# A change to a kernel

A Trainium2 kernel in raw Bass. Each change is traced through the code before it is run; then its result is given, and at the end why.

## The inputs

From the reference program:

~~~python
D_MODEL = 1024
BATCH = 1
SEQ = 512
DEPTH = 1
HG_HEADS = 4
HG_KDIM = 128
HG_VDIM = 128
HG_WIDTH = HG_HEADS * HG_KDIM
HG_CHUNK = 64
ATT_GROUPS = ((128, 1), (512, 4), (2048, 16))
ATT_HEADS_PER_GROUP = 4
ATT_HEAD_DIM = 128
N_ATT_HEADS = ATT_HEADS_PER_GROUP * len(ATT_GROUPS)
ATT_QKV_WIDTH = N_ATT_HEADS * ATT_HEAD_DIM
ATT_WIDTH = ATT_HEADS_PER_GROUP * ATT_HEAD_DIM
ATT_BLOCK = 128
ALIBI_MAX = 8.0
COL_WIDTHS = (HG_WIDTH, HG_WIDTH, HG_HEADS * HG_VDIM, HG_HEADS * HG_VDIM,
              ATT_QKV_WIDTH, ATT_QKV_WIDTH, ATT_QKV_WIDTH, D_MODEL, D_MODEL)
IN_COLS = sum(COL_WIDTHS)
D_FF = 2816
CONV_W = 3
N_MOD = 6
EPS = 1e-6
kernel_name = "hybrid_hgrn2_dilated_attn_convffn_adaln"
_drawn_inputs = setup_inputs
def setup_inputs(seed: int = 0) -> dict:
    key = jax.random.key(seed)
    ks = jax.random.split(key, 18)
    nrm = jax.random.normal
    f32 = jnp.float32
    D = D_MODEL
    return {
        "x": nrm(ks[0], (BATCH, SEQ, D), f32),
        "c": nrm(ks[1], (BATCH, D), f32),
        "w_ada": nrm(ks[2], (DEPTH, D, N_MOD * D), f32) * (0.5 * D ** -0.5),
        "b_ada": nrm(ks[3], (DEPTH, N_MOD * D), f32) * 0.01,
        "g_norm_mix": 1.0 + 0.02 * nrm(ks[4], (DEPTH, D), f32),
        "w_in": nrm(ks[5], (DEPTH, D, IN_COLS), f32) * D ** -0.5,
        "lb_logits": 0.1 * nrm(ks[6], (DEPTH + 1, HG_WIDTH), f32),
        "g_hg_norm": 1.0 + 0.02 * nrm(ks[7], (DEPTH, HG_HEADS, HG_VDIM), f32),
        "w_branch_a": nrm(ks[8], (DEPTH, HG_HEADS * HG_VDIM, D), f32) * (HG_HEADS * HG_VDIM) ** -0.5,
        "w_branch_b": nrm(ks[9], (DEPTH, ATT_WIDTH, D), f32) * ATT_WIDTH ** -0.5,
        "w_out": nrm(ks[10], (DEPTH, D, D), f32) * D ** -0.5,
        "g_norm_ffn": 1.0 + 0.02 * nrm(ks[11], (DEPTH, D), f32),
        "w_up": nrm(ks[12], (DEPTH, D, 2 * D_FF), f32) * D ** -0.5,
        "conv_w": nrm(ks[13], (DEPTH, CONV_W, D_FF), f32) * CONV_W ** -0.5,
        "conv_b": 0.01 * nrm(ks[14], (DEPTH, D_FF), f32),
        "w_down": nrm(ks[15], (DEPTH, D_FF, D), f32) * D_FF ** -0.5,
        "g_final": 1.0 + 0.02 * nrm(ks[16], (D,), f32),
    }
def setup_inputs(seed=0):
    import zlib
    import numpy as np
    out = dict(_drawn_inputs(seed))
    spreads = {}
    factors = {'b_ada': 3.143,
     'g_norm_mix': 4.412,
     'lb_logits': 8.0,
     'g_hg_norm': 7.074,
     'g_norm_ffn': 13.767,
     'conv_b': 39.059,
     'g_final': 8.287}
    for name, (base, spread) in spreads.items():
        noise = np.random.default_rng([zlib.crc32(name.encode()), seed]).standard_normal(out[name].shape)
        drawn = base * np.exp(spread * noise) if base else spread * noise
        out[name] = __import__('jax').numpy.asarray(drawn.astype(out[name].dtype))
    for name, factor in factors.items():
        out[name] = (out[name] * factor).astype(out[name].dtype)
    return out
~~~

## The kernel

This version passes the check below. Parts that the changes do not touch are left out, as marked.

~~~python
from contextlib import ExitStack
import numpy as np
import concourse.bass as bass
from concourse import mybir
F32 = mybir.dt.float32
F32R = mybir.dt.float32r
I8 = mybir.dt.int8
ALU = mybir.AluOpType
ACT = mybir.ActivationFunctionType
AX_X = mybir.AxisListType.X
P = 128
D = 1024
S = 512
KT = D // P
TT = S // P
# ... lines 16 to 23 left out
D_FF = 2816
FT = D_FF // P
EPS = 1e-6
# ... lines 27 to 35 left out
U_A = U_GB + 4
U_B = U_A + 2
# ... lines 38 to 44 stand in the diff
LEVELS = 7
SLOT_DIAG = 4
SLOT_DIAG_SUM = 5
SLOT_LEVEL = 6
SLOT_HVT = 6
SLOT_KDT, SLOT_UPD, SLOT_O, SLOT_SS = 13, 14, 15, 16
# ... lines 51 to 57 stand in the diff
    _n = MOD_FIRST + sum(len(v) for v in MOD_UNITS.values())
    MOD_UNITS[_u] = tuple(range(_n, _n + (2 if _u in MOD_TWICE else 1)))
# ... lines 60 to 65 left out
def plan_banks():
    uses, table, turn = [0] * 8, {}, {"gemm": 0, "small": 0, "rows": 0, "start": 0, "mod1": 0, "fourth": 0, "zero": 0, "one": 0, "turn": 0, "out": 0}
# ... lines 68 to 73 left out
        table[name] = (b, uses[b])
# ... lines 75 to 92 left out
    for half in range(2):
        for j in range(KT // 2):
            use(("xT2", half, j), "turn")
    base = list(uses)
# ... lines 97 to 104 stand in the diff
        p, what = divmod(u - U_PAIR, 3)
        return 4 if what == 2 and pair(p)[2] == 1 else 2
    if U_A <= u < U_OUT:
        return 4
    return 2 if u < U_OUT else 0
# ... lines 110 to 144 left out
BANKS = plan_banks()
# ... lines 146 to 153 left out
def layer_kernel(nc, x, c, w_ada, b_ada, g_norm_mix, w_in, lb_logits, g_hg_norm, w_branch_a, w_branch_b, w_out,
                 g_norm_ffn, w_up, conv_w, conv_b, w_down, g_final, out):
    with ExitStack() as ctx:
        BASE = 16512
        def at(name, kb, shape, dt=F32):
            return nc.alloc_sbuf_tensor_at(name, shape, dt, offset=BASE + int(kb * KB))
# ... lines 160 to 171 left out
        part = at("part", 96, [P, 2, 512])
# ... lines 173 to 210 left out
        sgb = at("sgb", 16, [P, KT, S])
        m_hi = at("m_hi", 90, [P, KT, S], F32R)
# ... lines 213 to 228 stand in the diff
        part2 = [at(f"part2_{i}", kb, [P, 256]) for i, kb in enumerate((78, 81.5, 85, 88.5))]
        B_ADA, G_MIX, G_FFN, G_HG, LB, N_VEC = 0, 48, 56, 64, 68, 76
        off = 200.0
        def small(name, cols, rows=P, dt=F32):
# ... lines 233 to 259 left out
        ssq = small("ssq", 12)
        ssp = small("ssp", 16)
# ... lines 262 to 271 left out
        bank = [ctx.enter_context(nc.psum_tensor(f"bank{i}", [P, 512], F32)) for i in range(8)]
        def sem(name):
            return ctx.enter_context(nc.semaphore(name))
        full = [sem(f"bank_full{b}") for b in range(8)]
        free = [sem(f"bank_free{b}") for b in range(8)]
        raw_in = [sem(f"raw_in{i}") for i in range(2)]
        hi_done = sem("hi_done")
# ... lines 279 to 290 stand in the diff
        mod1_done = sem("mod1_done")
        mod2_done = sem("mod2_done")
        part_chain = [sem("part_chain0"), sem("part_chain1")]
        gf_in = sem("gf_in")
# ... lines 295 to 301 left out
        sq_done = sem("sq_done")
        rstd_done = sem("rstd_done")
        xn_done = [sem("xn_act"), sem("xn_dve")]
# ... lines 305 to 311 stand in the diff
        ssq_done = sem("ssq_done")
# ... lines 313 to 325 left out
        mfull_done, mhi_done, mlo_done = sem("mfull_done"), sem("mhi_done"), sem("mlo_done")
# ... lines 327 to 334 stand in the diff
        x2_done, y_done, out_done = sem("x2_done"), sem("y_done"), sem("out_done")
        def claim(eng, name):
            b, n = BANKS[name]
            if n:
                eng.wait_ge(free[b], n)
            return bank[b]
        def filled(ins, name):
            ins.then_inc(full[BANKS[name][0]], 1)
        def ready(eng, name):
            b, n = BANKS[name]
            eng.wait_ge(full[b], n + 1)
            return bank[b]
        def release(ins, name):
            ins.then_inc(free[BANKS[name][0]], 1)
# ... lines 349 to 354 stand in the diff
        def h2_part(half, k):
# ... lines 356 to 358 left out
        def h2_low_count(half, k):
            return sum(h2_low_engine(half, j) == h2_low_engine(half, k) for j in range(k + 1))
        def h2_low_wait(eng, half, k):
            eng.wait_ge(h2_lo_done[half][h2_low_engine(half, k)], h2_low_count(half, k))
# ... lines 363 to 367 left out
        def cols_of(w, c0):
            return w[0][:, bass.ds(c0, 256)].rearrange("(k p) c -> p k c", p=P)
# ... lines 370 to 385 left out
        out_tok = out[0].rearrange("(t p) d -> p t d", p=P)
        block = ctx.enter_context(nc.Block())
        @block.sync
        def _(sp):
            def rows(dst, r0, src, n):
                sp.dma_start(dst[r0:r0 + n, :], src).then_inc(vec_in, 16)
            def load_unit(u, src, slot):
                sp.wait_ge(hi_done, u - 1)
                sp.wait_ge(lo_done, u - 1)
                width = src.shape[2]
                sp.dma_start(raw[slot][:, :].rearrange("p (k c) -> p k c", c=width), src).then_inc(raw_in[slot], 16)
            def gate_row(w):
                src = gates_dram[KT * w:KT * (w + 1), :].rearrange("(a k) p -> a (k p)", a=1)
                sp.dma_start((g1_row, g2_row)[w][:, :], src.broadcast_to([P, D])).then_inc(gate_in[w], 16)
            def group_rows(h):
                sp.dma_start(wg[h % 2][:, :, :], wg_dram[h:h + 1].broadcast_to([P, NG, S])).then_inc(wg_in[h % 2], 16)
            sp.dma_start(c_rows[:, :], c.rearrange("b (k p) -> (b k) p", p=P)).then_inc(c_in, 16)
            for t in range(TT):
                sp.dma_start(x_in[:, t, :], x_tok[:, t, :]).then_inc(x_in_s[t], 16)
            def ada_half(j, half):
# ... lines 406 to 412 stand in the diff
                                 unit_source(u)[:, 2 * j:2 * j + 2, :]).then_inc(share_in[j], 16)
# ... lines 414 to 431 left out
            sp.dma_start(raw[2][:, :].rearrange("p (k c) -> p k c", c=256), unit_source(2)).then_inc(raw_in[0], 16)
            for u in range(U_UP):
                if u >= 3:
                    load_unit(u, unit_source(u), u % 2)
                if u == SLOT_GATES + 4:
                    evacuated(sp, "gates")
                    sp.dma_start(gates_dram, gates[:, :]).then_inc(gates_out, 16)
                    sp.wait_ge(gates_out, 16)
                    ready(sp, ("O", PAIRS - 1, 1))
                    gate_row(0)
                if u == U_B + 2:
# ... lines 443 to 450 stand in the diff
                    sp.wait_ge(wg_out, 16)
                    group_rows(0)
                    ready(sp, ("mod2", max(MOD_UNITS)))
                    group_rows(1)
                if SLOT_BC + 3 < u <= SLOT_BC + 5:
                    h = u - SLOT_BC - 2
                    sp.wait_ge(ybfull_done, h - 1)
                    group_rows(h)
                if u - 1 == MOD_SLOT:
                    ready(sp, ("o", HEADS - 1))
                for n in MOD_UNITS.get(u - 1, ()):
# ... lines 462 to 483 stand in the diff
            def link(ins):
                n_chain[0] += 1
                ins.then_inc(pchain, 1)
                pool.wait_ge(pchain, n_chain[0])
            def select(t, pattern, base, mult, op=ALU.is_ge, fill=0.0):
                link(pool.affine_select(out=t, in_=t, compare_op=op, fill=fill, base=base, pattern=pattern,
# ... lines 490 to 494 left out
            pool.memset(epsc[:, :], EPS).then_inc(consts, 1)
# ... lines 496 to 532 left out
            def low_part(u, slot):
                pool.wait_ge(hi_done, u + 1)
                for i in range(4):
                    cols = slice(512 * i, 512 * i + 512)
                    ins = pool.tensor_tensor(wlo[slot][:, cols], raw[slot][:, cols], whi[slot][:, cols].bitcast(F32),
                                             ALU.subtract)
                ins.then_inc(lo_done, 1)
# ... lines 540 to 572 left out
            low_h2(0, 7)
# ... lines 574 to 603 stand in the diff
        def _(act):
            def high_part(slot, landed):
# ... lines 606 to 614 stand in the diff
                    else:
                        act.wait_ge(out_used, c + 1)
                elif u > 2:
                    ready(act, ("g", u - 2, tiles_of(u - 2) - 1))
                    if u == 3:
                        act.wait_ge(hi_done, 3)
                high_part(u % 2, 16 * (u // 2 + 1))
# ... lines 622 to 739 left out
            def softmax_exp(p):
                g, h0, _ = pair(p)
                for hh in range(2):
                    act.wait_ge(nmax_done, 2 * p + hh + 1)
                    at_ = 0
                    for q in range(TT):
                        n = sum(b[0] == q for b in blocks_of(p)) * P
                        col = (g * TT + q) * HEADS + h0 + hh
# ... lines 748 to 828 left out
            def row_square(c, t):
                cols = slice(512 * c, 512 * c + 512)
                evacuated(act, ("out", c, t))
                act.activation(xn_ffn[:, t, cols], x1[:, t, cols], ACT.Square,
                               accum_out=ssp[:, 4 * t + c:4 * t + c + 1]).then_inc(ssp_done, 1)
            def xn_again(t, cols):
                act.wait_ge(rstd_done, 2 + t)
                act.activation(xn_ffn[:, t, cols], x1[:, t, cols], ACT.Copy,
                               scale=rstd[:, TT + t:TT + t + 1]).then_inc(xn2_done[t], 1)
            def high_pair(half, j):
                k = 2 * j
                act.wait_ge(h2_tmp_done, half * KT // 2 + j + 1)
                act.activation(h_hi[:, k, HALF[half]], h2_part(half, k), ACT.Copy).then_inc(h2_hi_done, 1)
# ... lines 842 to 848 left out
                act.activation(h_hi[:, k, HALF[half]], h2_part(half, k), ACT.Copy).then_inc(h2_hi_done, 1)
            for u in range(U_UP):
                if u >= 2:
                    unit_high(u + 1)
                small_results(u)
                evacuate(u)
            high_part(1, 8 * (U_UP + 2))
# ... lines 856 to 899 stand in the diff
            scaled_out(3, slice(0, 512), y_last[3, 0], 6)
        @block.tensor
        def _(pe):
# ... lines 903 to 935 left out
            def unit_parts(u, slot, width):
                pe.wait_ge(lo_done, u + 1)
                return [w[slot][:, :].rearrange("p (k c) -> p k c", c=width) for w in (whi, wlo)]
            def three_passes(o, lhs, rhs, k, last_k, start=None, skip=False):
                for i, (a, bb) in enumerate(((0, 0), (0, 1), (1, 0))):
                    ins = mm(o, lhs[a], rhs[bb], start=(k == 0 and i == 0) if start is None else start and i == 0,
                             stop=k == last_k and i == 2, skip_group_check=skip)
                return ins
# ... lines 944 to 962 left out
            def first_two_tiles(u, width):
                slot = 2 if u == 2 else u % 2
                hi, lo = (w[slot][:, :].rearrange("p (k c) -> p k c", c=width) for w in (whi, wlo))
# ... lines 966 to 988 left out
            def out_products(u):
                c, kh = divmod(u - U_OUT, 2)
                parts = unit_parts(u, u % 2, 512)
# ... lines 992 to 1039 left out
            def small(u):
# ... lines 1041 to 1097 left out
                for p in range(PAIRS):
# ... lines 1099 to 1123 left out
                    if u == s + 2:
# ... lines 1125 to 1130 left out
                        for hh in range(2):
# ... lines 1132 to 1135 left out
                            for n, (q, k) in enumerate(blocks):
                                first = n == 0 or blocks[n - 1][0] != q
                                last = n == len(blocks) - 1 or blocks[n + 1][0] != q
# ... lines 1139 to 1148 left out
                if u in (SLOT_STAT, SLOT_STAT + 1):
                    name, src = (("mT", nmax), ("sT", ssum))[u - SLOT_STAT]
                    for g in range(NG):
                        b = claim(pe, (name, g))
                        for q in range(TT):
                            col = (g * TT + q) * HEADS
# ... lines 1155 to 1165 left out
            def growing_products(j, u):
# ... lines 1167 to 1170 left out
                parts = [w[u][:, :].rearrange("p (k c) -> p k c", c=256) for w in (whi, wlo)]
# ... lines 1172 to 1219 left out
            def up_tiles(name, half, i):
                parts = unit_parts(2 * i + U_UP + half, half, 256)
# ... lines 1222 to 1225 left out
            def first_values():
                hi, lo = (w[1][:, :].rearrange("p (k c) -> p k c", c=256) for w in (whi, wlo))
                pe.wait_ge(hi_done, U_UP + 2)
                for bk, n in two_banks("val"):
                    pe.wait_ge(free[bk], n)
# ... lines 1231 to 1235 left out
                pe.wait_ge(lo_done, U_UP + 2)
                for t, (bk, _) in enumerate(two_banks("val")):
# ... lines 1238 to 1240 left out
                    ins.then_inc(full[bk], 1)
            parts = unit_parts(U_UP, 0, 256)
            for bk, n in two_banks("gate"):
                pe.wait_ge(free[bk], n)
            for half in range(2):
                for k in range(KT):
                    h2_low_wait(pe, half, k)
                    up_step(two_banks("gate"), parts, k, HALF[half], half == 1)
# ... lines 1249 to 1278 stand in the diff
            def link(ins):
                n_chain[0] += 1
                ins.then_inc(dchain, 1)
                dve.wait_ge(dchain, n_chain[0])
# ... lines 1283 to 1288 left out
            def partial_sums(unit, sums):
# ... lines 1290 to 1301 left out
                tt(sums, sums, unit[:, 1, :], ALU.add).then_inc(part_done, 1)
            def pair_sums(j):
                acc = bank[6][:, :]
                if j:
                    dve.wait_ge(pair_done, j)
                if j >= 2:
# ... lines 1308 to 1314 stand in the diff
                    elif k < KT - 1:
                        link(stt(acc, ada[j][:, k, :], sc, acc, ALU.mult, ALU.add))
                    else:
                        stt(part[:, j % 2, :], ada[j][:, k, :], sc, acc, ALU.mult, ALU.add).then_inc(pair_done, 1)
# ... lines 1319 to 1322 left out
            def modulated(j):
# ... lines 1324 to 1326 left out
                tt(a1[:, cols], b[:, 2:4], weighted_bias[:, cols], ALU.add).then_inc(mod1_done, 1)
                release(tt(mod[:, cols], b[:, 0:2], vec[:, B_ADA + 2 * j:B_ADA + 2 * j + 2], ALU.add), ("mod1", j))
            def low_h(k):
                dve.wait_ge(h_hi_done, k + 1)
                tt(h_lo[:, k, :], h_part(k), h_hi[:, k, :].bitcast(F32), ALU.subtract).then_inc(h_lo_done[k], 1)
            def low_h2(half, k):
                dve.wait_ge(h2_hi_done, half * KT + k + 1)
                tt(h_lo[:, k, HALF[half]], h2_part(half, k), h_hi[:, k, HALF[half]].bitcast(F32),
                   ALU.subtract).then_inc(h2_lo_done[half][0], 1)
# ... lines 1336 to 1362 left out
            def small_results(u):
                if u == SLOT_DIAG:
                    for h in range(HEADS):
                        dve.wait_ge(f_done, h + 1)
                        q, kk, dst = (a[:, h, :].rearrange("p (pr two tok) -> p pr two tok", two=2, tok=P)
# ... lines 1368 to 1701 left out
            for u in range(U_UP):
# ... lines 1703 to 1709 left out
                if u == SLOT_KDT:
# ... lines 1711 to 1713 left out
                    link(ins)
                if u == SLOT_SS + 2:
                    for h in range(HEADS):
# ... lines 1717 to 1756 stand in the diff
        "w_out", "g_norm_ffn", "w_up", "conv_w", "conv_b", "w_down", "g_final"]
# ... lines 1758 to 1772 left out
~~~

## The check

Each version is built for the chip and then run in the instruction-level simulator with its race detector on. The run must end, and the outputs must be finite and agree with the reference within bounds. A version can fail by a data race, a semaphore race, a deadlock, NaN or inf, wrong values, a read of memory that it has not written, or a refusal by the build. The simulator fills memory that was never written with NaN and refuses most reads of bytes that still belong to an earlier tile.

## Change 1, to the kernel above

~~~diff
--- before.py
+++ after.py
@@ -38,7 +38,12 @@
 U_OUT = U_B + 2
 U_UP = U_OUT + 4
 U_DOWN = U_UP + FT
-N_UNITS = U_DOWN + FT // 2
+STEPS = FT // 2
+PRODUCTS = {1: ((0, 1), 0), 5: ((2, 3), 0), 7: ((4, 5), 1), 3: ((4, 5), 0), 4: ((6, 7), 0), 2: ((6, 7), 1), 6: ((0, 1), 1)}
+FIRST, SECOND = (3, 4), ((1, 5, 7), (2, 6))
+SLOTS = 6
+PARTS = ((0, 4), (4, 8), (8, STEPS))
+LAST_ORDER = ((0, 1), (1, 1), (0, 0), (1, 0), (2, 0), (2, 1), (3, 0), (3, 1))
 C_HG, C_AQ = 3 * HW, 4 * HW
 C_AK, C_AV = C_AQ + NG * HW, C_AQ + 2 * NG * HW
 C_GATES = C_AQ + 3 * NG * HW
@@ -51,7 +56,7 @@
 SLOT_STAT = U_PAIR + 3 * PAIRS + 2
 SLOT_BC = SLOT_STAT + 3
 MOD_FIRST = 8
-OUT_HALVES = ((1, 0), (1, 1), (2, 0), (2, 1), (3, 0), (3, 1))
+OUT_HALVES = ((2, 0), (2, 1), (3, 0), (3, 1))
 MOD_SLOT, MOD_TWICE = 17, (19, 20, 22, 23, 26)
 MOD_UNITS = {}
 for _u in range(MOD_SLOT, MOD_SLOT + 11):
@@ -97,8 +102,11 @@
     for i, name in enumerate(("gate0", "gate1", "val0", "val1")):
         table[name] = (i, base[i])
         uses[i] += FT // 2
-    for b in range(8):
-        table[("y", b // 2, b % 2)] = (b, uses[b])
+    for q in (3, 4, 1, 5, 7, 2, 6):
+        for j in range(2):
+            b = PRODUCTS[q][0][j]
+            table[("P", q, j)] = (b, uses[b])
+            uses[b] += 1
     return table
 def tiles_of(u):
     if U_PAIR <= u < U_HG:
@@ -213,16 +221,32 @@
         m_lo = at("m_lo", 32, [P, KT, S], F32R)
         x1 = at("x1", 48, [P, TT, D])
         g1_row = at("g1_row", 72, [P, D])
-        g2_row = at("g2_row", 112, [P, D])
-        gf_row = at("gf_row", 108, [P, D])
+        g2_row = at("g2_row", 44, [P, D])
+        gf_row = at("gf_row", 196, [P, D])
         xn_ffn = at("xn_ffn", 0, [P, TT, D])
         h_tmp2 = [at("h_tmp2a", 116, [P, 2, S]), at("h_tmp2b", 44, [P, 2, S])]
-        act_hi = at("act_hi", 0, [P, FT, S], F32R)
-        act_lo = at("act_lo", 64, [P, FT, S], F32R)
-        conv = at("conv", 44, [P, 2, S])
-        gelu = at("gelu", 116, [P, 2, S])
-        xg = at("xg", 168, [P, TT, D])
+        gated_up = at("gated_up", 44, [P, 2, S])
+        mix_hi = at("mix_hi", 0, [P, 3, STEPS, 256], F32R)
+        mix_lo = at("mix_lo", 64, [P, 3, STEPS, 256], F32R)
+        mix = at("mix", 64, [P, 4, STEPS, 256])
+        mix2_hi = [at(f"mix2_hi{i}", 11 * i, [P, STEPS, 256], F32R) for i in range(2)]
+        mix2_lo = [at(f"mix2_lo{i}", kb, [P, STEPS, 256], F32R) for i, kb in enumerate((97, 33))]
+        mix2 = [mix[:, 3, :, :], at("mix2_1", 33, [P, STEPS, 256])]
+        own_hi = at("own_hi", 200.5, [P, 2, 256], F32R)
+        own_lo = at("own_lo", 202.5, [P, 2, 256], F32R)
+        dn_raw = at("dn_raw", 108, [P, 2048])
+        dn_hi = at("dn_hi", 116, [P, 2, 512], F32R)
+        dn_lo = at("dn_lo", 110, [P, 2, 512], F32R)
+        def three(name, kb, step, dt=F32):
+            return at(name, kb, [P, 3, step], dt)[:, :, 0:512]
+        places = ((120, 136, 512), (128, 152, 512), (126, 150, 2048), (144, 160, 512), (168, 174, 512), (108, 114, 512))
+        sl_raw = [three(f"sl_raw{i}", a, n) for i, (a, _, n) in enumerate(places)]
+        sl_hi = [three(f"sl_hi{i}", b, n, F32R) for i, (_, b, n) in enumerate(places)]
+        sl_lo = [three(f"sl_lo{i}", a, n, F32R) for i, (a, _, n) in enumerate(places)]
+        y_sum = at("y_sum", 180, [P, TT, D])
+        xg = at("xg", 64, [P, TT, D])
         squares = at("squares", 184, [P, TT, D])
+        x2_squares = at("x2_squares", 80, [P, TT, D])
         masks = at("masks", 116, [P, LEVELS, 2, P // 2], I8)
         diag = at("diag", 118, [P, S], I8)
         ada2 = [at(f"ada2_{i}", 16 + 8 * i, [P, KT, 256]) for i in range(2)]
@@ -279,12 +303,18 @@
         share_in = [sem(f"share_in{j}") for j in range(KT // 2)]
         hi_share, lo_share = sem("hi_share"), sem("lo_share")
         lo_done = sem("lo_done")
-        down_used = sem("down_used")
+        own_hi_done, own_lo_done = sem("own_hi_done"), sem("own_lo_done")
+        mix_done, mixhi_done, mixlo_done = sem("mix_done"), sem("mixhi_done"), sem("mixlo_done")
+        mix2hi_done, mix2lo_done = sem("mix2hi_done"), sem("mix2lo_done")
+        dn_diff, dnhi_done, dnlo_done, dn_used = (
+            sem("dn_diff"), sem("dnhi_done"), sem("dnlo_done"), sem("dn_used"))
+        slsum_done, slhi_done, sl_used = sem("slsum_done"), sem("slhi_done"), sem("sl_used")
+        sllo_done = [sem("sllo_pool"), sem("sllo_dve")]
         out_used = sem("out_weights_used")
         x_in_s = [sem(f"x_landed{t}") for t in range(TT)]
         x_again = sem("x_again")
         c_in, vec_in = sem("c_in"), sem("vec_in")
-        ada_in = [[sem(f"ada_in{j}_{half}") for half in range(2)] for j in range(KT // 2)]
+        landings = [sem(f"landings{i}") for i in range(2 * (KT // 2))]
         pair_done = sem("ada_pair_summed")
         ada2_in = [sem(f"ada2_in{i}") for i in range(2)]
         part_done = sem("part_done")
@@ -305,7 +335,6 @@
         xn2_done = [sem(f"xn_ffn_tile{t}") for t in range(TT)]
         h2_tmp_done, h2_hi_done = sem("h2_tmp_done"), sem("h2_hi_done")
         h2_lo_done = [[sem(f"h2_lo_{eng}_half{half}") for eng in ("dve", "pool")] for half in range(2)]
-        mean0_done = sem("mean0_done")
         h_hi_done = sem("h_hi_done")
         h_lo_done = [sem(f"h_lo{k}") for k in range(KT)]
         ssp_done = sem("ssp_done")
@@ -327,8 +356,7 @@
         gp_done = sem("gp_done")
         gates_out = sem("gates_out")
         gate_in = [sem(f"gate_in{w}") for w in range(2)]
-        conv0_done, tap_done, gelu_done, ahi_done, alo_done = (
-            sem("conv0_done"), sem("tap_done"), sem("gelu_done"), sem("ahi_done"), sem("alo_done"))
+        conv0_done, tap_done, gelu_done = sem("conv0_done"), sem("tap_done"), sem("gelu_done")
         xg_done = sem("xg_done")
         root_last = sem("root_last")
         y_last = {(t, half): sem(f"y_tile{t}_half{half}") for t, half in OUT_HALVES}
@@ -349,6 +377,15 @@
         def evacuated(eng, name):
             b, n = BANKS[name]
             eng.wait_ge(free[b], n + 1)
+        def up_over(eng, name, i=STEPS - 1):
+            b, n = BANKS[f"{name}1"]
+            eng.wait_ge(full[b], i + (n + 1))
+        def landed(n):
+            return 32 + sum(32 if m < STEPS else 16 for m in range(n % SLOTS, n + 1, SLOTS))
+        def products_of(n):
+            return SECOND[0] if n < STEPS else SECOND[1]
+        def rows_after(t, half):
+            return LAST_ORDER.index((t, half)) + 1
         def h_part(k):
             return h_tmp[:, k % 4, :]
         HALF = [slice(0, S // 2), slice(S // 2, S)]
@@ -406,7 +443,7 @@
                 ks = slice(4 * half, 4 * half + 4)
                 for i in range(2):
                     sp.dma_start(ada[j][:, ks, 256 * i:256 * i + 256],
-                                 cols_of(w_ada, D * i + 256 * j)[:, ks, :]).then_inc(ada_in[j][half], 16)
+                                 cols_of(w_ada, D * i + 256 * j)[:, ks, :]).then_inc(landings[2 * j + half], 16)
             def first_shares(j):
                 for u in range(2):
                     sp.dma_start(raw[u][:, 512 * j:512 * j + 512].rearrange("p (k c) -> p k c", c=256),
@@ -443,8 +480,6 @@
                     ready(sp, ("g", U_B - 1, 3))
                     sp.wait_ge(yblo_done, HEADS)
                     sp.dma_start(x1[:, :, :], x_tok).then_inc(x_again, 16)
-                    gate_row(1)
-                    sp.dma_start(gf_row[:, :], g_final.rearrange("(a d) -> a d", a=1).broadcast_to([P, D])).then_inc(gf_in, 16)
                 if u == SLOT_BC + 3:
                     sp.wait_ge(crow_done, 1)
                     sp.dma_start(wg_dram, m_row[:, :, :]).then_inc(wg_out, 16)
@@ -462,22 +497,57 @@
                     if n >= MOD_FIRST + 2:
                         sp.wait_ge(part_done, n - MOD_FIRST - 1)
                     sp.dma_start(ada2[n % 2][:, :, :], cols_of(w_ada, 256 * n)).then_inc(ada2_in[n % 2], 16)
-            with sp.Fori(0, FT // 2) as i:
+            def down_rows(i):
+                return w_down[0][bass.ds(i * 256, 256), :].rearrange("(k p) c -> p k c", p=P)
+            def load_down(i):
+                sp.dma_start(dn_raw[:, :].rearrange("p (k c) -> p k c", k=2), down_rows(i)).then_inc(landings[SLOTS], 16)
+            def load_up(i):
                 load_unit(2 * i + U_UP, cols_of(w_up, i * 256), 0)
                 load_unit(2 * i + U_UP + 1, cols_of(w_up, i * 256 + D_FF), 1)
-            def down_rows(i):
-                return w_down[0][bass.ds(i * 256, 256), :].rearrange("(k p) c -> p k c", p=P)
-            with sp.Fori(0, FT // 4) as i:
-                load_unit(2 * i + U_DOWN, down_rows(2 * i), 0)
-                load_unit(2 * i + U_DOWN + 1, down_rows(2 * i + 1), 1)
-            load_unit(N_UNITS - 1, down_rows(FT // 2 - 1), 0)
-            sp.wait_ge(y_done, 1)
-            sp.dma_start(out_tok[:, 0, :], x1[:, 0, :]).then_inc(out_done, 16)
+            def load_slot(n):
+                raw_, got, i = sl_raw[n % SLOTS], landings[n % SLOTS], n % STEPS
+                if n >= SLOTS:
+                    sp.wait_ge(sl_used, n - SLOTS + 1)
+                rows_ = w_down[0][256 * i:256 * i + 256, :].rearrange("(k p) (b c) -> p k b c", p=P, b=2)
+                if n < STEPS:
+                    sp.dma_start(raw_[:, 0:2, :], rows_[:, 1, :, :]).then_inc(got, 16)
+                    sp.dma_start(raw_[:, 2, :], rows_[:, 0, 0, :]).then_inc(got, 16)
+                else:
+                    sp.dma_start(raw_[:, 0:2, :], rows_[:, 0, :, :]).then_inc(got, 16)
+            load_up(0)
+            load_up(1)
+            load_down(0)
+            with sp.Fori(1, STEPS - 1) as i:
+                load_up(i + 1)
+                sp.wait_ge(dn_used, i)
+                load_down(i)
+            sp.wait_ge(lo_done, U_DOWN - 1)
+            load_slot(0)
+            sp.wait_ge(lo_done, U_DOWN)
+            load_slot(1)
+            up_over(sp, "gate")
+            load_slot(2)
+            sp.wait_ge(dn_used, STEPS - 1)
+            load_down(STEPS - 1)
+            up_over(sp, "val")
+            load_slot(3)
+            load_slot(4)
+            sp.wait_ge(own_lo_done, STEPS)
+            sp.wait_ge(mix_done, STEPS)
+            gate_row(1)
+            sp.dma_start(gf_row[:, :], g_final.rearrange("(a d) -> a d", a=1).broadcast_to([P, D])).then_inc(gf_in, 16)
+            b, n = BANKS["P", FIRST[1], 1]
+            sp.wait_ge(full[b], n + 1)
+            for n in range(5, 2 * STEPS):
+                load_slot(n)
+            for t in range(2):
+                sp.wait_ge(y_done, t + 1)
+                sp.dma_start(out_tok[:, t, :], x1[:, t, :]).then_inc(out_done, 16)
             for t, half in OUT_HALVES:
                 cols = slice(512 * half, 512 * half + 512)
                 sp.wait_ge(y_last[t, half], 1)
                 sp.dma_start(out_tok[:, t, cols], x1[:, t, cols]).then_inc(out_done, 16)
-            sp.wait_ge(out_done, 16 * (1 + len(OUT_HALVES)))
+            sp.wait_ge(out_done, 16 * (2 + len(OUT_HALVES)))
         @block.gpsimd
         def _(pool):
             n_chain = [0]
@@ -574,30 +644,49 @@
             for k in range(1, KT, 2):
                 low_h2(1, k)
             low_part(U_UP + 1, 1)
-            with pool.Fori(0, (N_UNITS - U_UP) // 2 - 1) as i:
+            def low_down(i):
+                pool.wait_ge(dnhi_done, i + 1)
+                for b in range(2):
+                    ins = pool.tensor_tensor(dn_lo[:, b, :], dn_raw[:, 512 * (b + 1):512 * (b + 2)],
+                                             dn_hi[:, b, :].bitcast(F32), ALU.subtract)
+                ins.then_inc(dnlo_done, 1)
+            def low_slot(n):
+                s_ = n % SLOTS
+                pool.wait_ge(slhi_done, n + 1)
+                for b in (2, 1) if n < STEPS else (0,):
+                    ins = pool.tensor_tensor(sl_lo[s_][:, b, :], sl_raw[s_][:, b, :], sl_hi[s_][:, b, :].bitcast(F32),
+                                             ALU.subtract)
+                ins.then_inc(sllo_done[0], 1)
+            with pool.Fori(0, STEPS - 1) as i:
                 low_part(2 * i + U_UP + 2, 0)
                 low_part(2 * i + U_UP + 3, 1)
-            low_part(N_UNITS - 1, 0)
+                low_down(i)
+            low_slot(0)
+            low_slot(1)
+            low_down(STEPS - 1)
+            for n in range(2, 2 * STEPS):
+                low_slot(n)
             pool.wait_ge(gf_in, 16)
             def final_weight(t, half):
                 cols = slice(512 * half, 512 * half + 512)
-                pool.wait_ge(x2_done, 2 * t + half + 1)
+                pool.wait_ge(x2_done, rows_after(t, half))
                 pool.tensor_tensor(xg[:, t, cols], x1[:, t, cols], gf_row[:, cols], ALU.mult).then_inc(xg_done, 1)
             def last_root(t):
                 col = slice(2 * TT + t, 2 * TT + t + 1)
-                pool.wait_ge(sq_done, TT + 2 * t + 1)
-                link(pool.tensor_scalar(ssq[:, col], ssp[:, 2 * t:2 * t + 1], 1.0, EPS, ALU.mult, ALU.add))
-                pool.wait_ge(sq_done, TT + 2 * t + 2)
-                link(pool.tensor_tensor(ssq[:, col], ssq[:, col], ssp[:, 2 * t + 1:2 * t + 2], ALU.add))
+                first, last = sorted((0, 1), key=lambda half: rows_after(t, half))
+                pool.wait_ge(sq_done, TT + rows_after(t, first))
+                link(pool.tensor_scalar(ssq[:, col], ssp[:, 2 * t + first:2 * t + first + 1], 1.0, EPS, ALU.mult, ALU.add))
+                pool.wait_ge(sq_done, TT + rows_after(t, last))
+                link(pool.tensor_tensor(ssq[:, col], ssq[:, col], ssp[:, 2 * t + last:2 * t + last + 1], ALU.add))
                 pool.tensor_tensor(rstd[:, col], ssq[:, col], mhalf[:, 0:1], ALU.pow).then_inc(root_last, 1)
+            final_weight(0, 1)
+            final_weight(1, 1)
             final_weight(0, 0)
-            final_weight(0, 1)
             last_root(0)
             final_weight(1, 0)
-            final_weight(1, 1)
             last_root(1)
+            final_weight(2, 0)
             last_root(2)
-            final_weight(2, 0)
             final_weight(3, 0)
             last_root(3)
         @block.scalar
@@ -606,9 +695,7 @@
                 act.wait_ge(raw_in[slot], landed - 16)
                 act.activation(whi[slot][:, :], raw[slot][:, :], ACT.Copy).then_inc(hi_done, 1)
             def unit_high(u):
-                if u > U_DOWN + 1:
-                    act.wait_ge(down_used, u - 1 - U_DOWN)
-                elif u >= U_OUT + 2:
+                if u >= U_OUT + 2:
                     c, kh = divmod(u - 2 - U_OUT, 2)
                     if kh:
                         ready(act, ("out", c, TT - 1))
@@ -856,44 +943,93 @@
             for j in range(KT // 2):
                 high_pair(1, j)
             CW = convc[:, :]
-            with act.Fori(0, FT // 2) as i:
+            def first_tap(i):
                 for t in range(2):
                     bk, n = BANKS[f"gate{t}"]
                     act.wait_ge(full[bk], i + (n + 1))
-                    act.activation(conv[:, t, :], bank[bk][:, :], ACT.Identity,
+                    act.activation(gated_up[:, t, :], bank[bk][:, :], ACT.Identity,
                                    scale=CW[:, bass.ds(2 * i + (2 * FT + t), 1)],
                                    bias=CW[:, bass.ds(2 * i + (3 * FT + t), 1)]).then_inc(conv0_done, 1)
-                high_part(0, 8 * (U_UP + 4) + 16 * i)
+            def gelus(i):
                 for t in range(2):
                     bk, n = BANKS[f"gate{t}"]
                     act.wait_ge(free[bk], i + (n + 1))
-                    act.activation(gelu[:, t, :], conv[:, t, :], ACT.Gelu_apprx_tanh).then_inc(gelu_done, 1)
+                    act.activation(gated_up[:, t, :], gated_up[:, t, :], ACT.Gelu_apprx_tanh).then_inc(gelu_done, 1)
+            def high_down(i):
+                act.wait_ge(dn_diff, i + 1)
+                act.activation(dn_hi[:, :, :], dn_raw[:, 512:1536].rearrange("p (b c) -> p b c", b=2),
+                               ACT.Copy).then_inc(dnhi_done, 1)
+            def high_own(i):
                 for t in range(2):
                     bk, n = BANKS[f"val{t}"]
                     act.wait_ge(free[bk], i + (n + 1))
-                    act.activation(act_hi[:, bass.ds(2 * i + t, 1), :].rearrange("p a s -> p (a s)"), gelu[:, t, :],
-                                   ACT.Copy).then_inc(ahi_done, 1)
+                corners = gated_up[:, :, :].rearrange("p t (j s) -> p (t j) s", j=2)[:, 0:4:3, :]
+                act.activation(own_hi[:, :, :], corners, ACT.Copy).then_inc(own_hi_done, 1)
+            def high_mix(i):
+                act.wait_ge(mix_done, i + 1)
+                act.activation(mix_hi[:, :, bass.ds(i, 1), :].rearrange("p c a s -> p c (a s)"),
+                               mix[:, 0:3, bass.ds(i, 1), :].rearrange("p c a s -> p c (a s)"),
+                               ACT.Copy).then_inc(mixhi_done, 1)
+            def high_slot(n):
+                s_, q = n % SLOTS, len(products_of(n))
+                act.wait_ge(slsum_done, n + 1)
+                act.activation(sl_hi[s_][:, 0:q, :], sl_raw[s_][:, 0:q, :], ACT.Copy).then_inc(slhi_done, 1)
+            def kept_product(q):
+                half = 1 if q == 3 else 0
+                for j in range(2):
+                    b = ready(act, ("P", q, j))
+                    for t in (j, 2 + j):
+                        ins = act.activation(y_sum[:, t, 512 * half:512 * half + 512], b[:, :], ACT.Copy)
+                    release(ins, ("P", q, j))
+            def high_mix2(part):
+                a, b = PARTS[part]
+                act.wait_ge(sl_used, b)
+                for i in range(2):
+                    act.activation(mix2_hi[i][:, a:b, :], mix2[i][:, a:b, :], ACT.Copy).then_inc(mix2hi_done, 1)
+            first_tap(0)
+            with act.Fori(0, STEPS - 1) as i:
+                high_part(0, 8 * (U_UP + 4) + 16 * i)
+                gelus(i)
+                high_down(i)
+                up_over(act, "val", i)
                 high_part(1, 8 * (U_UP + 4) + 16 * i)
-            for u in range(U_DOWN + 2, N_UNITS):
-                unit_high(u)
+                high_own(i)
+                high_mix(i)
+                act.wait_ge(own_lo_done, i + 1)
+                first_tap(i + 1)
+            i = STEPS - 1
+            high_slot(0)
+            gelus(i)
+            high_slot(1)
+            high_down(i)
+            up_over(act, "val")
+            high_slot(2)
+            high_own(i)
+            high_mix(i)
+            for n in range(3, 2 * STEPS):
+                high_slot(n)
+                if n == 3:
+                    kept_product(3)
+                if n == 4:
+                    kept_product(4)
+                if n in (8, 11, 14):
+                    high_mix2((8, 11, 14).index(n))
             def scaled_out(t, cols, landed, weighted):
                 act.wait_ge(xg_done, weighted)
                 act.wait_ge(root_last, t + 1)
                 act.activation(x1[:, t, cols], xg[:, t, cols], ACT.Copy,
                                scale=rstd[:, 2 * TT + t:2 * TT + t + 1]).then_inc(landed, 1)
             def square(t, half):
-                act.wait_ge(x2_done, 2 * t + half + 1)
+                act.wait_ge(x2_done, rows_after(t, half))
                 cols = slice(512 * half, 512 * half + 512)
-                act.activation(squares[:, t, cols], x1[:, t, cols], ACT.Square, scale=D ** -0.5,
+                act.activation(x2_squares[:, t, cols], x1[:, t, cols], ACT.Square, scale=D ** -0.5,
                                accum_out=ssp[:, 2 * t + half:2 * t + half + 1]).then_inc(sq_done, 1)
-            for t, half in ((0, 0), (0, 1), (1, 0)):
+            for t, half in LAST_ORDER[0:4]:
                 square(t, half)
-            scaled_out(0, slice(0, D), y_done, 2)
-            square(1, 1)
+            scaled_out(0, slice(0, D), y_done, 3)
+            scaled_out(1, slice(0, D), y_done, 4)
             square(2, 0)
             square(2, 1)
-            scaled_out(1, slice(0, 512), y_last[1, 0], 3)
-            scaled_out(1, slice(512, D), y_last[1, 1], 4)
             scaled_out(2, slice(0, 512), y_last[2, 0], 5)
             square(3, 0)
             square(3, 1)
@@ -1249,30 +1385,68 @@
                     if half == 0 and k == 6:
                         turned(1)
             first_values()
-            with pe.Fori(0, FT // 2 - 1) as i:
+            def first_down(i, start, stop):
+                pe.wait_ge(own_lo_done, i + 1)
+                pe.wait_ge(dnlo_done, i + 1)
+                for b, q in enumerate(FIRST):
+                    for j in range(2):
+                        o = claim(pe, ("P", q, j)) if start else bank[BANKS["P", q, j][0]]
+                        tok = slice(j * P, (j + 1) * P)
+                        ins = three_passes(o[:, :], [a[:, b, tok] for a in (own_hi, own_lo)], [w[:, b, :] for w in (dn_hi, dn_lo)],
+                                           0, 0 if stop else 1, start=start, skip=True)
+                        if stop:
+                            filled(ins, ("P", q, j))
+                if not stop:
+                    ins.then_inc(dn_used, 1)
+            def up_and_down(i, start):
                 up_tiles("gate", 0, i + 1)
+                first_down(i, start, False)
                 up_tiles("val", 1, i + 1)
-            def down_tiles(i, tiles):
-                u = U_DOWN + i
-                parts = unit_parts(u, u % 2, 1024)
-                pe.wait_ge(alo_done, 2 * i + 2)
-                for t in tiles:
-                    tok = slice(t * P, (t + 1) * P)
-                    for half in range(2):
-                        if i == 0:
-                            claim(pe, ("y", t, half))
-                        for kk in range(2):
-                            k = 2 * i + kk
-                            ins = three_passes(bank[2 * t + half][:, :], [a[:, k, tok] for a in (act_hi, act_lo)],
-                                               [w[:, kk, half * 512:half * 512 + 512] for w in parts], k, FT - 1)
-                        if i == FT // 2 - 1:
-                            filled(ins, ("y", t, half))
+            def slot_product(n, q, j):
+                s_, i, order = n % SLOTS, n % STEPS, products_of(n)
+                b = {1: 2, 5: 1, 7: 0, 2: 0, 6: 1}[q]
+                pe.wait_ge(sllo_done[q in (7, 6)], n + 1)
+                if i == 0:
+                    claim(pe, ("P", q, j))
+                tok = slice(j * P, (j + 1) * P)
+                if n < STEPS:
+                    acts = [a[:, order.index(q), i, tok] for a in (mix_hi, mix_lo)]
+                else:
+                    pe.wait_ge(mix2lo_done, 2 * (1 + [i < last for _, last in PARTS].index(True)))
+                    acts = [a[order.index(q)][:, i, tok] for a in (mix2_hi, mix2_lo)]
+                ins = three_passes(bank[BANKS["P", q, j][0]][:, :], acts, [w[s_][:, b, :] for w in (sl_hi, sl_lo)], i, STEPS - 1,
+                                   skip=True)
+                if i == STEPS - 1:
+                    filled(ins, ("P", q, j))
                 return ins
-            for i in range(FT // 2 - 2):
-                down_tiles(i, range(TT)).then_inc(down_used, 1)
-            for tiles in ((0, 1, 2), (3,)):
-                for i in (FT // 2 - 2, FT // 2 - 1):
-                    down_tiles(i, tiles)
+            up_and_down(0, True)
+            with pe.Fori(1, STEPS - 1) as i:
+                up_and_down(i, False)
+            pe.wait_ge(mixlo_done, STEPS - 1)
+            for n in range(3):
+                for q in (1, 5):
+                    for j in range(2):
+                        slot_product(n, q, j)
+            first_down(STEPS - 1, False, True)
+            for j in range(2):
+                for n in range(3):
+                    ins = slot_product(n, 7, j)
+                    if j:
+                        ins.then_inc(sl_used, 1)
+            for n in range(3, 2 * STEPS - 3):
+                if n == STEPS - 1:
+                    pe.wait_ge(mixlo_done, STEPS)
+                for q in products_of(n):
+                    for j in range(2):
+                        ins = slot_product(n, q, j)
+                        if n == STEPS and (q, j) == (2, 0):
+                            ins.then_inc(sl_used, 1)
+                if n != STEPS - 1:
+                    ins.then_inc(sl_used, 1)
+            for j in range(2):
+                for q in SECOND[1]:
+                    for n in range(2 * STEPS - 3, 2 * STEPS):
+                        slot_product(n, q, j)
         @block.vector
         def _(dve):
             n_chain = [0]
@@ -1308,7 +1482,7 @@
                     ready(dve, ("mod1", j - 2))
                 for k in range(KT):
                     if k % 4 == 0:
-                        dve.wait_ge(ada_in[j][k // 4], 16 * 2)
+                        dve.wait_ge(landings[2 * j + k // 4], 16 * 2)
                     sc = csilu[:, k:k + 1]
                     if k == 0:
                         link(ts(acc, ada[j][:, k, :], sc, None, ALU.mult))
@@ -1717,40 +1891,141 @@
                         dve.wait_ge(rs_done, h + 1)
                         stt(yh[:, h, :], o_sb[:, h, :], vec[:, G_HG + h:G_HG + h + 1], o_rs[:, h, :], ALU.mult, ALU.mult)
             CW = convc[:, :]
-            with dve.Fori(0, FT // 2) as i:
+            def taps(i):
                 for t in range(2):
                     dve.wait_ge(conv0_done, 2 * i + t + 1)
                     bk = BANKS[f"gate{t}"][0]
-                    tt_ = conv[:, t, 1:S]
+                    tt_ = gated_up[:, t, 1:S]
                     stt(tt_, bank[bk][:, 0:S - 1], CW[:, bass.ds(2 * i + (FT + t), 1)], tt_, ALU.mult,
                         ALU.add).then_inc(tap_done, 1)
                     dve.wait_ge(tap_done, 2 * i + t + 1)
-                    tt_ = conv[:, t, 2:S]
+                    tt_ = gated_up[:, t, 2:S]
                     stt(tt_, bank[bk][:, 0:S - 2], CW[:, bass.ds(2 * i + t, 1)], tt_, ALU.mult,
                         ALU.add).then_inc(free[bk], 1)
+            def down_differences(i):
+                dve.wait_ge(landings[SLOTS], 16 * (i + 1) + 32)
+                blocks = dn_raw[:, :].rearrange("p (b c) -> p b c", b=4)
+                tt(blocks[:, 1:3, :], blocks[:, 1:3, :], blocks[:, ::-3, :], ALU.subtract).then_inc(dn_diff, 1)
+            def gate_times_value(i):
                 for t in range(2):
                     bk, n = BANKS[f"val{t}"]
                     dve.wait_ge(full[bk], i + (n + 1))
                     dve.wait_ge(gelu_done, 2 * i + t + 1)
-                    tt(gelu[:, t, :], gelu[:, t, :], bank[bk][:, :], ALU.mult).then_inc(free[bk], 1)
+                    tt(gated_up[:, t, :], gated_up[:, t, :], bank[bk][:, :], ALU.mult).then_inc(free[bk], 1)
+            def up_written(i):
                 for t in range(2):
-                    dve.wait_ge(ahi_done, 2 * i + t + 1)
-                    hi = act_hi[:, bass.ds(2 * i + t, 1), :].rearrange("p a s -> p (a s)")
-                    lo = act_lo[:, bass.ds(2 * i + t, 1), :].rearrange("p a s -> p (a s)")
-                    tt(lo, gelu[:, t, :], hi.bitcast(F32), ALU.subtract).then_inc(alo_done, 1)
+                    bk, n = BANKS[f"val{t}"]
+                    dve.wait_ge(free[bk], i + (n + 1))
+            def mixes(i):
+                (e0, e1), (o0, o1) = ([gated_up[:, t, 256 * j:256 * j + 256] for j in range(2)] for t in range(2))
+                def sums(slots):
+                    return mix[:, slots, bass.ds(i, 1), :].rearrange("p c a s -> p c (a s)")
+                def one(tile):
+                    return tile[:, bass.ds(i, 1), :].rearrange("p a s -> p (a s)")
+                tt(sums(slice(0, 4, 3)), gated_up[:, 0, :].rearrange("p (j s) -> p j s", j=2),
+                   o1.unsqueeze(1).broadcast_to([P, 2, 256]), ALU.add)
+                tt(one(mix[:, 1, :, :]), e0, o0, ALU.add)
+                tt(one(mix[:, 2, :, :]), o0, o1, ALU.subtract)
+                tt(one(mix2[1]), e1, e0, ALU.subtract).then_inc(mix_done, 1)
+            def low_own(i):
+                dve.wait_ge(own_hi_done, i + 1)
+                corners = gated_up[:, :, :].rearrange("p t (j s) -> p (t j) s", j=2)[:, 0:4:3, :]
+                tt(own_lo[:, :, :], corners, own_hi[:, :, :].bitcast(F32), ALU.subtract).then_inc(own_lo_done, 1)
+            def low_mix(i):
+                dve.wait_ge(mixhi_done, i + 1)
+                hi, lo, whole = (a.rearrange("p c a s -> p c (a s)") for a in (
+                    mix_hi[:, :, bass.ds(i, 1), :], mix_lo[:, :, bass.ds(i, 1), :], mix[:, 0:3, bass.ds(i, 1), :]))
+                tt(lo, whole, hi.bitcast(F32), ALU.subtract).then_inc(mixlo_done, 1)
+            def slot_sum(n):
+                s_ = sl_raw[n % SLOTS]
+                dve.wait_ge(landings[n % SLOTS], landed(n))
+                if n < STEPS:
+                    ins = tt(s_[:, 0:3:2, :], s_[:, 0:3:2, :], s_[:, 1:2, :].broadcast_to([P, 2, 512]), ALU.add)
+                else:
+                    ins = tt(s_[:, 1, :], s_[:, 1, :], s_[:, 0, :], ALU.add)
+                ins.then_inc(slsum_done, 1)
+            def low_slot(n):
+                s_, b = n % SLOTS, 0 if n < STEPS else 1
+                dve.wait_ge(slhi_done, n + 1)
+                tt(sl_lo[s_][:, b, :], sl_raw[s_][:, b, :], sl_hi[s_][:, b, :].bitcast(F32),
+                   ALU.subtract).then_inc(sllo_done[1], 1)
+            def low_mix2(part):
+                a, b = PARTS[part]
+                for i in range(2):
+                    dve.wait_ge(mix2hi_done, 2 * part + i + 1)
+                    tt(mix2_lo[i][:, a:b, :], mix2[i][:, a:b, :], mix2_hi[i][:, a:b, :].bitcast(F32),
+                       ALU.subtract).then_inc(mix2lo_done, 1)
+            def y_cols(t, half):
+                return y_sum[:, t, 512 * half:512 * half + 512]
+            def finished(q, j, t, half):
+                b, cols = ready(dve, ("P", q, j)), slice(512 * half, 512 * half + 512)
+                link(tt(b[:, :], b[:, :], y_cols(t, half), ALU.add))
+                link(tt(b[:, :], b[:, :], g2_row[:, cols], ALU.mult))
+                tt(x1[:, t, cols], x1[:, t, cols], b[:, :], ALU.add).then_inc(x2_done, 1)
+            def product_1(j):
+                b = ready(dve, ("P", 1, j))
+                for q in FIRST:
+                    evacuated(dve, ("P", q, j))
+                tt(y_cols(j, 0), y_cols(j, 0), b[:, :], ALU.add)
+                ins = tt(y_cols(2 + j, 1), y_cols(2 + j, 1), b[:, :], ALU.add)
+                release(ins, ("P", 1, j))
+                evacuated(dve, ("P", 1, j))
+            def product_5(j):
+                b = ready(dve, ("P", 5, j))
+                link(tt(y_cols(j, 0), y_cols(j, 0), b[:, :], ALU.subtract))
+                finished(5, j, j, 1)
+            def product_2(j):
+                b = ready(dve, ("P", 2, j))
+                link(tt(y_cols(2 + j, 1), y_cols(2 + j, 1), b[:, :], ALU.subtract))
+                finished(2, j, 2 + j, 0)
+            with dve.Fori(0, STEPS - 1) as i:
+                taps(i)
+                down_differences(i)
+                gate_times_value(i)
+                up_written(i)
+                mixes(i)
+                low_own(i)
+                low_mix(i)
+            i = STEPS - 1
+            slot_sum(0)
+            slot_sum(1)
+            taps(i)
+            slot_sum(2)
+            low_slot(0)
+            low_slot(1)
+            down_differences(i)
+            gate_times_value(i)
+            up_written(i)
+            mixes(i)
+            low_own(i)
+            low_mix(i)
+            for n in range(3, 2 * STEPS):
+                slot_sum(n)
+                low_slot(n - 1)
+                if n in (9, 12, 16):
+                    low_mix2((9, 12, 16).index(n))
+                if n == 14:
+                    product_1(0)
+                    product_1(1)
+                    dve.wait_ge(gate_in[1], 16)
+                if n == 15:
+                    product_5(0)
+                if n == 16:
+                    product_5(1)
+                if n == 17:
+                    finished(7, 0, 0, 0)
+                if n == 18:
+                    finished(7, 1, 1, 0)
+            low_slot(2 * STEPS - 1)
             dve.wait_ge(gf_in, 16)
-            dve.wait_ge(gate_in[1], 16)
             def weighted_out(t, half):
                 cols = slice(512 * half, 512 * half + 512)
                 dve.wait_ge(root_last, t + 1)
                 stt(x1[:, t, cols], x1[:, t, cols], rstd[:, 2 * TT + t:2 * TT + t + 1], gf_row[:, cols], ALU.mult,
                     ALU.mult).then_inc(y_last[t, half], 1)
-            for t in range(TT):
-                for half in range(2):
-                    cols = slice(512 * half, 512 * half + 512)
-                    b = ready(dve, ("y", t, half))
-                    link(tt(b[:, :], b[:, :], g2_row[:, cols], ALU.mult))
-                    tt(x1[:, t, cols], x1[:, t, cols], b[:, :], ALU.add).then_inc(x2_done, 1)
+            for j in range(2):
+                product_2(j)
+                finished(6, j, 2 + j, 1)
             weighted_out(2, 1)
             weighted_out(3, 1)
 _INS = ["x", "c", "w_ada", "b_ada", "g_norm_mix", "w_in", "lb_logits", "g_hg_norm", "w_branch_a", "w_branch_b",
~~~

### Trace

1. Hunks in order.
- Constants: `N_UNITS` goes; `STEPS` = 11, `PRODUCTS`, `SLOTS` = 6, `PARTS`, `LAST_ORDER`.
- `OUT_HALVES` loses tile 1.
- `plan_banks`: `("P", q, j)` replaces `("y", ...)`.
- SBUF: `g2_row` at 44, `gf_row` 196, `xg` 64; new `gated_up`, `mix*`, `own_*`, `dn_*`, `sl_*`, `y_sum`, `x2_squares`.
- New semaphores; `ada_in` becomes `landings`; `mean0_done`, `down_used`, `ahi_done`, `alo_done` go.
- Helpers `up_over`, `landed`, `products_of`, `rows_after`.
- SP: renamed increments; gate and final rows move late; `load_down`, `load_slot`, stores.
- Pool: `low_down`, `low_slot`, reordered tail.
- ACT: `unit_high` shortened; new loop, `kept_product`, `high_mix2`.
- PE: `first_down`, `slot_product`.
- DVE: renamed wait; differences, mixes, sums, assembly.

2. Algebra, with A11=e0, A12=o0, A21=e1, A22=o1 and B blocks 0..3 = B11, B12, B21, B22. `blocks[:, ::-3, :]` gives blocks 3, 0, so `dn` holds B12−B22, B21−B11: P3=e0(B12−B22), P4=o1(B21−B11). A first-pass slot loads (B21, B22, B11); `slot_sum` makes (B21+B22, B22, B11+B22). With b = 2, 1, 0: P1=(e0+o1)(B11+B22), P5=(e0+o0)B22, P7=(o0−o1)(B21+B22). Second pass: P2=(e1+o1)B11, P6=(e1−e0)(B11+B12). Assembly: tile j half 0 = P4+P1−P5+P7, half 1 = P3+P5; tile 2+j half 0 = P4+P2, half 1 = P3+P1−P2+P6. These are Strassen's identities.

3. Banks. P3 uses 4, 5 and P4 uses 6, 7, apart from the up banks 0..3. P7 and P2 claim them after `release(ins, ("P", q, j))` in `kept_product`. P1 claims 0, 1 after `taps(10)`; P5 claims 2, 3 after `gate_times_value(10)`; P6 claims 0, 1 after `product_1` releases. Each bank holds one group at a time.

4. Is `landed` right? The passing wait is `16 * 2` per ada semaphore, hence base 32. landed(0)=64, landed(6)=96, landed(11)=32+32+16=80 (slot 5: n=5, 11), landed(12)=112. `down_differences(0)` waits 48. Counts agree. `load_slot(n)` waits `sl_used >= n-5`; increments number 3 for n=0..2, one each for 3..9, slot 10's at (n=11, q=2, j=0), then 11..18: 19 in total, and n=21 needs 16. The Trainium skill, page "TensorE: Matmul & The Clock Gate", says matmuls finish in program order, so the deferred increment covers slot 10.

5. Slot places against `raw`, `whi`, `wlo`, `h_hi`, `h_lo`: those addresses are left out, so the waits before `load_slot(0..4)` cannot be tested. Among slots: slot 2 raw takes 126–128, 134–136, 142–144; hi takes 150–152, 158–160, 166–168. These fall in the gaps between slot 0 (120–126, 136–142), slot 1 (128–134, 152–158), slot 3 (144–150, 160–166) and slot 4 (168–180). Slot 5 (108–120) covers `dn_*`, and SP first waits for `full` of ("P", 4, 1), the last reader.

6. The `dn` chain: DMA, `dn_diff`, `dnhi_done`, `dnlo_done`, PE, `dn_used`, next DMA. `dn_lo` at 110–114 is columns 512:1536 of `dn_raw`, in place. `dn_used` reaches 10 and SP waits for at most 10.

7. Is `gated_up` overwritten early? `first_tap(i + 1)` follows `act.wait_ge(own_lo_done, i + 1)`, raised by `low_own(i)`, which is queued after `mixes(i)` on DVE. `high_mix(i)` waited `mix_done` as well. `g2_row` at 44–48 waits `own_lo_done` and `mix_done` at 11. `gelus` waits the gate `free`; `up_written` guards the same-engine read in `mixes`.

8. `own_hi`, `own_lo` at 200.5–204.5 lie above `off = 200.0`, where `small` starts. The allocations are left out; whether live columns sit there cannot be formed from the printed lines. The end is 16512 + 204.5·1024 = 225920 bytes, under 229376. Reuse: `high_own(i)` follows `up_over(act, "val", i)`; PE issued `first_down(i-1)` before `up_tiles("val", 1, i)`, so the readers are done. `high_own(0)` has no earlier reader.

9. `mix_lo` aliases `mix[:, 0:3]` (64–97); `mix2_lo[0]` at 97 is `mix[:, 3]`; `mix2_lo[1]` is `mix2[1]` at 33–44. `mix2_hi` at 0–22 overwrites components 0, 1 of `mix_hi`, steps a:b. `high_mix2` waits `sl_used >= b`: 4, 8, 11, so slots below b are consumed. `mixes(0)` writes over `xn_ffn`-era space only after the up matmuls began.

10. Deadlock in the hand-ordered tail? PE runs slots 0..2 for q=1, 5 before `first_down(10)`, needing `mixlo_done >= 10`, `sllo_done[0] >= 3` and `free` of banks 0..3. ACT `high_slot(2)` needs DVE `slot_sum(2)`, which needs `load_slot(2)` after `up_over(sp, "gate")`: reachable. DVE `low_slot(1)` needs `high_slot(1)`, behind `gelus(10)`, behind `taps(10)`, issued earlier. SP `load_down(10)` needs `dn_used >= 10`, raised before val 10. Pool orders slots 0, 1, `low_down(10)`, slot 2; `high_down(10)` precedes `high_slot(2)`. No cycle.

11. Later trips. PE P7 needs `sllo_done[1] >= 3`: `low_slot(2)` follows `slot_sum(3)`, loaded after val full. Its claim needs `kept_product(3)`, after `high_slot(3)`. SP loads slot 5 after P4 fills. `high_mix2(0)` after `high_slot(8)` needs slot 3 consumed, whose `low_slot(3)` came earlier. `high_mix2(2)` after n=14 needs `sl_used >= 11`, from (11, 2, 0): that needs Pool slot 11, `mix2lo_done >= 2`, bank 6 free; all earlier. P6 at n=11 claims bank 0 after `product_1(0)`, at DVE n=14: `slot_sum(14)` needs `load_slot(14)`, `sl_used >= 9`, reachable without P6. `low_slot(13)` needs `high_slot(13)` only. `slot_sum(16)` needs `sl_used >= 11`, met; `low_mix2(2)` follows it. n=17 needs 12, slot 11, now free to finish. i=8 (n=19) needs `mix2lo_done >= 6`, given at n=16.

12. `y_sum` (180–196): is the earlier content dead, and each column written first? `kept_product` writes all eight halves before `evacuated(dve, ("P", q, j))`; its release sits on the last copy of that bank. The second add of `product_1` carries the release that DVE then waits on; the first add has no increment of its own but precedes it in queue order, and further waits intervene before `product_5`. `link` guards each later read. What lived at 180–196 during the up loop is left out; `kept_product(3)` follows all up matmuls.

13. `xg` (64–80) and `x2_squares` (80–96) overwrite `mix_lo`. First write follows `x2_done >= 1`, after P5 j=0 filled. At n=10 PE order is q=1, 5, 7, so P5 j=1 and P7 still read `mix_lo` step 10. Is that ordered? `product_5(0)` follows `slot_sum(15)` (`sl_used >= 10`) and `low_slot(14)`; on DVE `sl_used >= 11` is first implied at `slot_sum(16)`, while ACT waits for it itself in `high_mix2(2)`, ahead of its squares. First writes: `xg[:, 0, 512:]` at 66–68 is component 0 (P1, filled); `x2_squares[:, 0, 512:]` at 82–84 is component 1, steps 7, 8, consumed at `sl_used >= 10`. The second writes (70–72, 86–88) follow `slot_sum(16)`. `mix2_lo[0]` starts at 97, untouched.

14. Tail counts: `xg_done` order (0,1), (1,1), (0,0), (1,0), (2,0), (3,0) matches weights 3, 4, 5, 6. `sq_done` follows `LAST_ORDER`. `last_root(2)` now sits after `final_weight(2, 0)`; ACT squares (2,1) before waiting weight 5. `out_done` totals 96. Pool touches no PSUM; each DVE op has at most one PSUM input.

15. No printed line shows a fault. The riskiest access is the overwrite of `mix_lo` by `x2_squares`, closed on ACT by the wait `sl_used >= 11` in `high_mix2(2)`, ahead of the squares. The untestable placements of steps 5 and 8, and the negative step `::-3`, remain open. A pass is forecast.

Verdict before the run: it passes the check (chance of passing: 62 in 100).

### Result

The version passed the check. It also gave the right result on a Trainium2 chip.

## Why change 1 passed

A near version read memory that it had not written, or went out of bounds:

~~~text
RuntimeError: Attempt to read data for sbuf tensor mix2_0_124 (id: 81) accessed memory that's potentially conflicting with
  - mix_119 (line 167, 
~~~

From that version to this one:

~~~diff
--- before.py
+++ after.py
@@ -232,5 +232,5 @@
         mix2_hi = [at(f"mix2_hi{i}", 11 * i, [P, STEPS, 256], F32R) for i in range(2)]
         mix2_lo = [at(f"mix2_lo{i}", kb, [P, STEPS, 256], F32R) for i, kb in enumerate((97, 33))]
-        mix2 = [at(f"mix2_{i}", kb, [P, STEPS, 256]) for i, kb in enumerate((97, 33))]
+        mix2 = [mix[:, 3, :, :], at("mix2_1", 33, [P, STEPS, 256])]
         own_hi = at("own_hi", 200.5, [P, 2, 256], F32R)
         own_lo = at("own_lo", 202.5, [P, 2, 256], F32R)
~~~

The weak place is the fourth sum, e1+o1, at 97–108 KiB. `mixes` writes components 0 and 3 in one instruction through `mix[:, slots, bass.ds(i, 1), :]` with `slice(0, 4, 3)`, so those bytes are written under the name `mix`. `mix` starts at 64 and each component is 11 KiB, so component 3 starts at 64 + 33 = 97. `high_mix2` and `low_mix2` read the bytes as `mix2[0]`.

The rule is the simulator's, as the check gives it: most reads are refused when the bytes still belong to another tensor; the message names the two that conflict. The near version declared `mix2_0` as a separate tensor at 97. Nothing writes under that name, since `mixes` writes only `mix2[1]` by name. The message names `mix2_0_124` against `mix_119`; the first such read is likely the copy in `high_mix2(0)`.

The line `mix2 = [mix[:, 3, :, :], at("mix2_1", 33, [P, STEPS, 256])]` makes reader and writer one tensor. The order holds too: `high_mix(10)` waits `mix_done >= 11` before any `high_mix2`. `low_mix2` then rewrites the range in place as `mix2_lo[0]`, the name that `slot_product` reads. Both versions address the same bytes, so the near version would likely compute the same values on a chip (not run).

The trace in hindsight. The forecast was right, but the trace ranked another access as riskiest: the `x2_squares` overwrite of steps 13 and 15. Step 9 came closest, noting that 97 is `mix[:, 3]`, yet it never asked under which name `mixes` writes and `high_mix2` reads those bytes. Steps 5 and 8 left placements open on left-out lines; the last sentence of step 9 and the end of step 12 rested on them. The simulator pass, with the right result on the chip, settles the slot places, `own_hi`/`own_lo` above 200, `y_sum` at 180 and the step `::-3` for this version.

To carry over. When one instruction writes several components of a hand-placed tensor and one component is later read through a list or alias, check that the alias is a view of the written tensor and not a second tensor at the same offset; the simulator refuses most reads through the latter.
